# A change to a kernel

A Trainium2 kernel in raw Bass. Each change is traced through the code before it is run; then its result is given, and at the end why.

## The inputs

From the reference program:

~~~python
D_MODEL = 1024
BATCH = 1
SEQ = 256
DEPTH = 2
GRID_W = 64
CTX_LEN = 256
N_MIXERS = 2
N_MOD = 9
D_FF = 2816
GMLP_D_FF = 6 * D_MODEL
GMLP_HALF = GMLP_D_FF // 2
CHUNK = 128
GMLP_GROUPS = 8
HEAD_DIM = 128
N_HEADS = D_MODEL // HEAD_DIM
N_KV_HEADS = 2
Q_DIM = N_HEADS * HEAD_DIM
KV_DIM = N_KV_HEADS * HEAD_DIM
ROPE_THETA = 10000.0
Q_BLOCK = 128
LN_EPS = 1e-5
RMS_EPS = 1e-6
ALPHA = (2.0 * DEPTH) ** 0.25
BETA = (8.0 * DEPTH) ** -0.25
N_A = (DEPTH + 1) // 2
N_B = DEPTH // 2
EPS = 1e-6
NEG_INF = -1e30
HEAD_DIM_2 = 64
ATT_HEADS = 8
ATT_WIDTH = ATT_HEADS * HEAD_DIM_2
MOBA_BLOCK = 256
MOBA_TOPK = 3
MOBA_Q_CHUNK = 32
CONV_WIDTH = 256
CONV_GROUPS = 4
CONV_KERNEL = 31
GLA_HEADS = 4
GLA_DK = 64
GLA_DV = 64
GLA_KWIDTH = GLA_HEADS * GLA_DK
GLA_VWIDTH = GLA_HEADS * GLA_DV
GLA_GATE_RANK = 16
GLA_TAU = 16.0
GLA_CHUNK = 64
MIX_WIDTH = ATT_WIDTH + CONV_WIDTH + GLA_VWIDTH
FFN_RES = 0.5
_drawn_inputs = setup_inputs
def setup_inputs(seed=0):
    out = dict(first_inputs(seed))
    for name, value in second_inputs(seed + 1).items():
        if name != "x":
            out[name + "_2"] = value
    return out
def setup_inputs(seed=0):
    import zlib
    import numpy as np
    out = dict(_drawn_inputs(seed))
    spreads = {}
    factors = {'ctx': 4.063,
     'b_mod': 3.234,
     'gmlp_ln_g': 8.0,
     'gmlp_ln_b': 8.0,
     'gmlp_b_s': 8.0,
     'attn_q_norm': 8.0,
     'attn_k_norm': 8.0,
     'ffn1_norm_2': 5.497,
     'mix_norm_2': 3.299,
     'q_norm_2': 8.0,
     'k_norm_2': 8.0,
     'conv_b_2': 8.0,
     'conv_norm_g_2': 19.009,
     'conv_norm_b_2': 49.742,
     'gla_gate_b_2': 7.935,
     'gla_out_norm_2': 7.383,
     'ffn2_norm_2': 5.323}
    for name, (base, spread) in spreads.items():
        noise = np.random.default_rng([zlib.crc32(name.encode()), seed]).standard_normal(out[name].shape)
        drawn = base * np.exp(spread * noise) if base else spread * noise
        out[name] = __import__('jax').numpy.asarray(drawn.astype(out[name].dtype))
    for name, factor in factors.items():
        out[name] = (out[name] * factor).astype(out[name].dtype)
    return out
~~~

## The kernel

This version passes the check below. Parts that the changes do not touch are left out, as marked.

~~~python
from contextlib import ExitStack
import numpy as np
import concourse.bass as bass
from concourse import mybir
P = 128
B2 = 6
F32 = mybir.dt.float32
F32R = mybir.dt.float32r
I32 = mybir.dt.int32
ALU = mybir.AluOpType
ACT = mybir.ActivationFunctionType
AX = mybir.AxisListType
D = 1024
KD = D // P
T = 256
TT = T // P
DEPTH = 2
D_FF = 2816
KF = D_FF // P
GROUPS = (12, 10)
# ... lines 21 to 24 left out
HEADS, KV_HEADS, HD = 8, 2, 128
QKV = (HEADS + 2 * KV_HEADS) * HD
# ... lines 27 to 30 left out
ALPHA = (2.0 * DEPTH) ** 0.25
LN_EPS, RMS_EPS = 1e-5, 1e-6
NEG = -1e30
FIRST = 2
# ... lines 35 to 38 left out
def plan():
    subs = []
    for l in range(DEPTH):
        both = (0, 1)
        last = l == DEPTH - 1
        mixer = "attn" if l % 2 else "gmlp"
        subs.append(dict(block=1, layer=l, kind="ffn", part=0, streams=both, post=both))
        subs.append(dict(block=1, layer=l, kind=mixer, part=1, streams=both, post=(0,) if last else both))
        subs.append(dict(block=1, layer=l, kind="ffn", part=2, streams=(0,) if last else both,
                         post=(0,) if last else both))
# ... lines 49 to 55 stand in the diff
        ns = len(s["streams"])
        n["pre"] += ns
        n["tr"] += ns + (s["kind"] in ("attn", "mix"))
        if s["kind"] == "ffn":
            n["unit"] += KF + KF // 2
            n["inq"] += KF
# ... lines 62 to 67 stand in the diff
            n["h"] += ns * 12
            n["sg"] += ns * 12
            n["group"] += ns
        elif s["kind"] == "attn":
# ... lines 72 to 82 stand in the diff
class Items(list):
    def __init__(self, block):
        self.d, self.masked = (HD, False) if block == 1 else (M_HD, True)
        n = HEADS if block == 1 else M_HEADS
        super().__init__((h, t, (t + 1) * P if self.masked else 2 * T) for h in range(n) for t in range(TT))
# ... lines 88 to 90 left out
        self.sem, self.names, self.at = sem, names.split(), 0
# ... lines 92 to 97 left out
    def wait(self, eng, name, turn):
        eng.wait_ge(self.sem, turn * len(self.names) + self.names.index(name) + 1)
class Steps:
    def __init__(self, eng, sem, start=0):
        self.eng, self.sem, self.n, self.loop = eng, sem, start, None
    def value(self, n=None):
        n = self.n if n is None else n
        return n if self.loop is None else n + self.loop[0] * self.loop[1]
    def mark(self, ins):
        ins.then_inc(self.sem, 1)
        self.n += 1
        return self.n
    def wait(self, n):
        self.eng.wait_ge(self.sem, self.value(n))
    def link(self, ins):
        self.wait(self.mark(ins))
    def enter(self, i, each):
        self.loop = (i, each)
        self.first = self.n
    def leave(self, times):
        i, each = self.loop
        assert self.n - self.first == each, (self.n - self.first, each)
        self.n, self.loop = self.first + each * times, None
def program(nc, ins, out, subs):
    u_end = subs[-1]["n_unit"] + dict(ffn=33, gmlp=72, attn=12, mix=16)[subs[-1]["kind"]]
    with ExitStack() as ctx:
        def sb(name, shape, dt=F32):
            return ctx.enter_context(nc.sbuf_tensor(name, shape, dt))
        def sem(name):
            return ctx.enter_context(nc.semaphore(name))
        x = sb("x", [P, 2, TT, D])
# ... lines 129 to 131 left out
        mraw = sb("mraw", [P, 2, 2, D])
        acc = sb("acc", [P, 2, D])
        biasrow = sb("biasrow", [P, D])
        gate = sb("gate", [P, 2, D])
        lnp = sb("lnp", [P, 2, D])
# ... lines 137 to 141 left out
        sg = sb("sg", [P, 2, 512])
# ... lines 143 to 161 left out
        def alias(*shapes):
            with ExitStack() as a:
                return [a.enter_context(nc.sbuf_tensor(n, s, d)) for n, s, d in shapes]
        xh, xl = alias(("xh", [P, KD, 2 * T], F32R), ("xl", [P, KD, 2 * T], F32R))
        qt_t, kt_t, qeo, sc_t, kvs, sts, cg_t = alias(
            ("qt_t", [64, G_HEADS, T], F32), ("kt_t", [64, G_HEADS, T], F32), ("qeo", [64, 2, G_HEADS, T], F32),
            ("sc_t", [P, TT * G_HEADS, P], F32), ("kvs", [64, G_HEADS, 4, G_D], F32),
            ("sts", [64, G_HEADS, 3, G_D], F32), ("cg_t", [32, T], F32))
        q2, k2, tm2, ch_t, cacc, ctok, cw_t = alias(
            ("q2", [64, M_HEADS, T], F32), ("k2", [64, M_HEADS, T], F32), ("tm2", [P, 2, 1024], F32),
            ("ch_t", [P, 2, T + 32], F32), ("cacc", [P, 2, T], F32), ("ctok", [P, TT, 256], F32),
# ... lines 173 to 178 stand in the diff
                                     ("vg", [P, TT, GM_GROUP], F32), ("gm_hl", [P, 1536], F32),
                                     ("v1", [P, GM_HALF], F32), ("gb", [P, 2, GM_GROUP], F32))
        v = (v0, v1)
        ql, kvc, _, qt1, kt1, tm1 = alias(("ql", [P, TT, QKV], F32), ("kvc", [P, TT, 2 * KV_HEADS * HD], F32),
                                        ("at_z", [P, TT, D], F32), ("qt1", [P, HEADS, T], F32),
                                        ("kt1", [P, KV_HEADS, 2 * T], F32), ("tm1", [P, 2, 1280], F32))
        proj, om, gg, e1, e2, e3, kt, ke = alias(
            ("proj", [P, TT, 3072], F32), ("om", [P, TT, D], F32), ("gg", [P, TT, 256], F32),
# ... lines 187 to 189 left out
        ps = ctx.enter_context(nc.psum_tensor("ps", [P, 8, 512], F32))
# ... lines 191 to 205 left out
        w_used = sem("w_used")
        mraw_full = [sem("mraw_full0"), sem("mraw_full1")]
        mod_used = sem("mod_used")
        first_full = [sem("first_full%d" % i) for i in range(6)]
        first_used, first_bias, first_rows = sem("first_used"), sem("first_bias"), sem("first_rows")
        bias_full, bias_used = sem("bias_full"), sem("bias_used")
        cols_ready, mcol_done = sem("cols_ready"), sem("mcol_done")
# ... lines 213 to 218 stand in the diff
        tr_act, tr_dve = sem("tr_act"), sem("tr_dve")
        x_mod = sem("x_mod")
        pre_hi, pre_ready = sem("pre_hi"), sem("pre_ready")
        ssq_ready, var_ready, rstd_ready = sem("ssq_ready"), sem("var_ready"), sem("rstd_ready")
# ... lines 223 to 242 left out
        block = ctx.enter_context(nc.Block())
        def mod_of(s):
            w, b = ("w_mod", "b_mod") if s["block"] == 1 else ("ada_w_2", "ada_b_2")
            return ins[w][s["layer"]].rearrange("(p j) n -> p j n", j=KD), ins[b], 3 * D * s["part"]
        def conds(s):
            return (0, 1)[:len(s["streams"])]
        def ffn_w(s):
            l = s["layer"]
            if s["block"] == 1:
# ... lines 252 to 265 left out
        def loop(eng, n, per, body, steps=None, each=0):
# ... lines 267 to 282 left out
        @block.sync
        def _(sp):
            unit = [FIRST]
            def load_mod(s, sec, q, mu):
                w, b, off = mod_of(s)
                if q == 0:
                    sp.wait_ge(bias_used, sec + (3 * s["i"] + 1))
                    sp.dma_start(biasrow[0:1, :], b[s["layer"]:s["layer"] + 1, bass.ds(sec * D + off, D)])\
                        .then_inc(bias_full, 16)
                sp.wait_ge(mod_used, mu)
                sp.dma_start(mraw[:, q % 2], w[:, 2 * q:2 * q + 2, bass.ds(sec * D + off, D)])\
                    .then_inc(mraw_full[q % 2], 16)
            def load(u, count, halves, by_column=False):
                slot = u % 2
                sp.wait_ge(wlo_done, count)
                for half, a in enumerate(halves):
# ... lines 299 to 314 left out
            for full in wraw_full:
                sp.sem_inc(full, 16 * FIRST)
            for full in mraw_full:
                sp.sem_inc(full, 64)
            sp.sem_inc(bias_full, 32)
# ... lines 320 to 330 left out
            for n in range(8):
# ... lines 332 to 336 left out
                sp.dma_start(first_w[:, n % 6], w[:, 2 * (n % 4):2 * (n % 4) + 2, at:at + D]).then_inc(first_full[n % 6], 16)
            for s in subs:
                nxt = after(s)
# ... lines 340 to 350 left out
                elif s["kind"] == "gmlp":
# ... lines 352 to 354 left out
                    for k, c in enumerate(s["streams"]):
# ... lines 356 to 361 left out
                        def group(idx, j, i):
# ... lines 363 to 374 left out
                    sp.wait_ge(w_used, unit[0])
# ... lines 376 to 391 left out
            sp.wait_ge(x_ready, subs[-1]["n_pre"] + len(subs[-1]["streams"]) + 1)
# ... lines 393 to 395 left out
        def _(pool):
# ... lines 397 to 417 left out
            for s in subs:
# ... lines 419 to 429 left out
                if s["kind"] == "ffn":
                    m0 = 0
                    for g, n in enumerate(GROUPS):
                        pool.wait_ge(w_used, s["n_unit"] + 18 * g)
                        split_h(n, s["n_inq"] + m0, s["n_h"] + m0, T * len(s["streams"]), 0)
                        m0 += n
                elif s["kind"] == "gmlp":
                    for k, c in enumerate(s["streams"]):
                        u0, q0 = s["n_unit"] + 36 * k + 12, s["n_inq"] + 24 * k + 12
                        power()
                        def group(idx, j, i):
                            pool.wait_ge(w_used, idx * 6 + u0)
# ... lines 442 to 448 left out
                elif s["kind"] == "mix":
                    turn, l = s["n_mix"], s["layer"]
                    pool.wait_ge(x_ready, s["n_pre"] + 1)
# ... lines 452 to 487 left out
        def _(act):
            steps = Steps(act, astep)
            def split_next(u, i=0, each=0):
                slot = (u + 1) % 2
                act.wait_ge(wraw_full[slot], i * (16 * each) + 32 * ((u + 1) // 2 + 1))
                act.wait_ge(w_used, i * each + u)
# ... lines 494 to 507 left out
            act.sem_inc(whi_done, FIRST)
            act.wait_ge(wraw_full[0], 16 * FIRST + 32)
            act.activation(wh[:, 0], wraw[:, 0], ACT.Copy).then_inc(whi_done, 1)
            def prepare_half(s, k, c, source=None):
# ... lines 512 to 514 left out
                for kc in range(4):
                    last = act.activation(ptmp[:, c, kc], ps[:, kc // 2, (kc % 2) * T:(kc % 2 + 1) * T], ACT.Identity,
                                          bias=modc[:, s["i"] % 2, 0, c, kc:kc + 1], scale=prea[:, c, kc:kc + 1])
                last.then_inc(tr_act, 1)
# ... lines 519 to 524 left out
            def copies(u0, q0, to):
                def evac(idx, j, i):
                    pair = (q0 + j) % 2
                    act.wait_ge(w_used, idx + (u0 + 1))
# ... lines 529 to 543 left out
            for s in subs:
                if s["block"] == 2:
                    act.wait_ge(x_ready, s["n_pre"] + 1)
# ... lines 547 to 551 left out
                if s["kind"] == "ffn":
                    W = T * len(s["streams"])
                    m0, u0 = 0, s["n_unit"]
                    for g, n in enumerate(GROUPS):
                        q0 = s["n_inq"] + m0
                        def evac(idx, j, i):
                            pair = (q0 + j) % 2
                            act.wait_ge(w_used, idx + (u0 + 1))
                            act.wait_ge(pair_free, idx + q0)
                            act.activation(sg[:, pair, 0:W], ps[:, 2 * pair, 0:W], ACT.Silu).then_inc(sg_ready, 1)
# ... lines 562 to 565 left out
                elif s["kind"] == "gmlp":
                    for k, c in enumerate(s["streams"]):
                        u0, q0 = s["n_unit"] + 36 * k, s["n_inq"] + 24 * k
                        def gelu(idx, j, i):
                            pair = (q0 + j) % 2
                            act.wait_ge(w_used, idx + (u0 + 1))
# ... lines 572 to 574 left out
                        if k:
                            act.wait_ge(y_evac, s["n_group"] + k)
                        phase(12, u0, 4, gelu)
                        u1, q1, g1 = u0 + 12, q0 + 12, s["n_sg"] + 12 * k
                        def group(idx, j, i):
                            for q in range(3):
                                split_next(u1 + q, idx, 6)
                                act.wait_ge(w_used, idx * 6 + (u1 + q + 1))
# ... lines 583 to 634 left out
        def _(dve):
            steps = Steps(dve, vstep)
            dve.memset(st[:], 0.0).then_inc(gb_used, 1)
            dve.sem_inc(wlo_done, FIRST + 1)
            dve.sem_inc(pair_free, FIRST + 1)
            dve.sem_inc(h_ready, FIRST + 1)
            dve.sem_inc(w_used, FIRST)
            dve.sem_inc(mod_used, 2 + 8)
            steps.link(dve.memset(biasrow[:], 0.0))
            dve.sem_inc(bias_used, 1 + 2)
            def mod_unit(s, sec, q):
# ... lines 646 to 652 left out
                for jj in range(2):
                    for c in cs:
                        v = 2 if s["block"] == 2 else c
                        op = dve.scalar_tensor_tensor(out=acc[:, c], in0=mraw[:, q % 2, jj],
                                                      scalar=svec[:, v, 2 * q + jj:2 * q + jj + 1],
                                                      in1=biasrow[:] if q == jj == 0 else acc[:, c],
                                                      op0=ALU.mult, op1=ALU.add)
                    if jj == 1:
                        op.then_inc(mod_used, 1)
                    elif q == 0:
                        op.then_inc(bias_used, 1)
                        dve.wait_ge(bias_used, sec + (3 * s["i"] + 2))
                    else:
                        steps.link(op)
# ... lines 667 to 676 left out
            def phase(n, u0, per, evac=None, mods=None, marks=0):
                def body(idx, j, i, split=True):
                    if split:
                        split_next(u0 + idx) if isinstance(idx, int) else split_next(u0 + j, i, per)
                    if mods is not None:
# ... lines 682 to 685 left out
                    if mods is not None and section_done(per, j, i) is not None:
                        mod_end(mods, section_done(per, j, i))
                each = marks + (3 if mods is not None else 0)
# ... lines 689 to 693 left out
            def factors(s):
                b, nc_ = s["i"] % 2, len(conds(s))
                dve.wait_ge(mcol_done, 3 * s["i"] + 3)
                if s["block"] == 1:
                    op = dve.tensor_scalar(prea[:, 0:nc_], modc[:, b, 1, 0:nc_], 1.0, None, ALU.add)
                else:
                    dve.wait_ge(gain_full, 16 * (s["i"] - B2 + 1))
                    op = dve.scalar_tensor_tensor(out=prea[:, 0], in0=modc[:, b, 1, 0], scalar=1.0, in1=gaincol[:],
                                                  op0=ALU.add, op1=ALU.mult)
                op.then_inc(x_mod, 1)
                dve.wait_ge(x_mod, s["i"] + 1)
                if s["block"] == 2:
                    dve.sem_inc(gain_used, 1)
# ... lines 707 to 712 left out
            def prepare_half(s, k, c):
                r = s["n_tr"] + k
                dve.wait_ge(tr_done, r + 1)
                for kc in range(4, 8):
                    last = dve.tensor_scalar(ptmp[:, c, kc], ps[:, kc // 2, (kc % 2) * T:(kc % 2 + 1) * T],
                                             prea[:, c, kc:kc + 1], modc[:, s["i"] % 2, 0, c, kc:kc + 1],
                                             ALU.mult, ALU.add)
                last.then_inc(tr_dve, 1)
                dve.wait_ge(tr_dve, r + 1)
                split_input(r, c)
            def gates(s):
                dve.wait_ge(gate_ps, s["i"] + 1)
                for c in range(len(s["post"])):
# ... lines 726 to 746 stand in the diff
                for c in s["post"]:
                    for t in range(TT):
                        for half in range(2):
                            m = steps.mark(dve.bn_stats(st[:, t, half], x[:, c, t, half * 512:(half + 1) * 512]))
                    steps.wait(m)
                    for t in range(TT):
                        m = steps.mark(dve.bn_aggr(mv[:, t], st[:, t, 0:2]))
                    steps.wait(m)
                    dve.tensor_scalar(rstd[:], mv[:, :, 1], LN_EPS, None, ALU.add).then_inc(var_ready, 1)
                    n_power[0] += 1
                    dve.wait_ge(rstd_ready, n_power[0])
                    for t in range(TT):
                        m = steps.mark(dve.tensor_scalar(x[:, c, t], x[:, c, t], mv[:, t, 0:1], rstd[:, t:t + 1],
                                                         ALU.subtract, ALU.mult))
                    for k, op in enumerate((ALU.mult, ALU.add)):
                        for t in range(TT):
# ... lines 763 to 768 stand in the diff
                dve.tensor_scalar(rstd[:], rstd[:], 1.0 / D, RMS_EPS, ALU.mult, ALU.add).then_inc(var_ready, 1)
                n_power[0] += 1
                dve.wait_ge(rstd_ready, n_power[0])
                for t in range(TT):
                    m = steps.mark(dve.tensor_scalar(z[:, t], x[:, 0, t], rstd[:, t:t + 1], None, ALU.mult))
                steps.wait(m)
                dve.sem_inc(z_ready, 1)
            def head_squares(src, nh, d, to, buf):
                steps.link(dve.tensor_tensor(buf[:, 0:nh * d], src, src, ALU.mult))
                return steps.mark(dve.reduce_sum(to, buf[:, 0:nh * d].rearrange("p (h d) -> p h d", h=nh), axis=AX.X))
            def head_factors(d):
                steps.link(dve.tensor_scalar(nrm[:], nrm[:], 1.0 / d, RMS_EPS, ALU.mult, ALU.add))
                dve.sem_inc(var_ready, 1)
                n_power[0] += 1
                dve.wait_ge(rstd_ready, n_power[0])
            def norm_heads(a, nh, d, factor, gain):
                a = a.rearrange("p (h d) -> p h d", h=nh)
                steps.link(dve.tensor_tensor(a, a, factor.unsqueeze(2).broadcast_to([P, nh, d]), ALU.mult))
                steps.link(dve.tensor_tensor(a, a, gain.unsqueeze(1).broadcast_to([P, nh, d]), ALU.mult))
            def rotate_heads(a, nh, d, cos, sin, buf):
# ... lines 789 to 793 left out
                dve.tensor_tensor(b[:, 0], lo, s_, ALU.mult)
                steps.link(dve.tensor_tensor(b[:, 1], hi, s_, ALU.mult))
                dve.tensor_tensor(lo, lo, c, ALU.mult)
                steps.link(dve.tensor_tensor(hi, hi, c, ALU.mult))
                dve.tensor_tensor(lo, lo, b[:, 1], ALU.subtract)
                steps.link(dve.tensor_tensor(hi, hi, b[:, 0], ALU.add))
            def softmax_items(n0, items, to):
                def maximum(n):
                    h, t, keys = items[n]
                    dve.wait_ge(s_ps, n0 + n + 1)
                    if items.masked:
                        own = ps[:, n % 2, keys - P:keys]
                        steps.link(dve.tensor_tensor(own, own, causal, ALU.add))
                    steps.link(dve.reduce_max(negm[:, n:n + 1], ps[:, n % 2, 0:keys], axis=AX.X))
                    dve.tensor_scalar(negm[:, n:n + 1], negm[:, n:n + 1], -items.scale, None, ALU.mult)\
# ... lines 809 to 811 left out
                for n, (h, t, keys) in enumerate(items):
# ... lines 813 to 816 left out
                    steps.link(dve.reciprocal(den[:, 1, n:n + 1], den[:, 0, n:n + 1]))
                    dve.wait_ge(o_ps, n0 + n + 1)
                    dve.tensor_scalar(to[:, t, h * items.d:(h + 1) * items.d], ps[:, 4 + n % 2, 0:items.d],
                                      den[:, 1, n:n + 1], None, ALU.mult).then_inc(o_taken, 1)
# ... lines 821 to 826 left out
            def rope_tables():
                posf, k, r = cg_tok[:, 0:TT], ang[:, 0], ang[:, 1]
                steps.link(dve.tensor_copy(posf, pos[:]))
                a = tm_ang
                for t in range(TT):
                    m = steps.mark(dve.tensor_scalar(a[:, t], freqs, posf[:, t:t + 1], None, ALU.mult))
                steps.wait(m)
                steps.link(dve.tensor_scalar(k, a, 1.0 / (2 * np.pi), ROUND, ALU.mult, ALU.add))
                steps.link(dve.tensor_scalar(k, k, ROUND, None, ALU.subtract))
                for i, part in enumerate(TURN):
                    steps.link(dve.scalar_tensor_tensor(out=r, in0=k, scalar=-part, in1=r if i else a,
                                                        op0=ALU.mult, op1=ALU.add))
                steps.link(dve.tensor_scalar(k, r, np.pi / 2, None, ALU.add))
                steps.link(dve.tensor_scalar(a, k, np.pi, -2 * np.pi, ALU.is_gt, ALU.mult))
                steps.link(dve.tensor_tensor(k, k, a, ALU.add))
                steps.link(dve.tensor_scalar(ang, ang, PI_BELOW, -PI_BELOW, ALU.min, ALU.max))
                dve.sem_inc(ang_ready, 1)
# ... lines 844 to 853 left out
            for sec in range(2):
                dve.wait_ge(first_used, 4 * (sec + 1))
                dve.wait_ge(first_bias, 16)
                dve.tensor_tensor(gate[0:nc_, sec], ps[0:nc_, 4 + 2 * sec:6 + 2 * sec].rearrange("p a b -> p (a b)"),
                                  gate[0:nc_, sec], ALU.add).then_inc(first_rows, 1)
# ... lines 859 to 862 left out
            dve.sem_inc(cols_ready, 1)
            dve.sem_inc(mcol_done, 1)
            dve.sem_inc(x_ready, len(subs[0]["streams"]))
            dve.wait_ge(whi_done, FIRST + 1)
            dve.tensor_tensor(wl[:, 0], wraw[:, 0], wh[:, 0].bitcast(F32), ALU.subtract).then_inc(wlo_done, 1)
            for s in subs:
                nxt = after(s)
                factors(s)
                if s["block"] == 2:
                    root_mean_square(s)
                for k, c in enumerate(s["streams"]):
                    prepare_half(s, k, c)
                gates(s)
                if s["kind"] == "ffn":
                    W = T * len(s["streams"])
                    m0, u0 = 0, s["n_unit"]
                    for g, n in enumerate(GROUPS):
                        q0, h0 = s["n_inq"] + m0, s["n_h"] + m0
                        g0 = s["n_sg"] + m0
                        def evac(idx, j, i):
                            pair = (q0 + j) % 2
                            dve.wait_ge(sg_ready, idx + (g0 + 1))
                            dve.wait_ge(h_ready, idx + h0)
                            dve.tensor_tensor(ht[:, pair, 0:W], ps[:, 2 * pair + 1, 0:W], sg[:, pair, 0:W], ALU.mult)\
                                .then_inc(pair_free, 1)
# ... lines 888 to 894 stand in the diff
                        u0, q0 = s["n_unit"] + 36 * k, s["n_inq"] + 24 * k
                        def stats(idx, j, i):
                            dve.wait_ge(pair_free, idx + (q0 + 2))
                            for t in range(TT):
                                op = dve.bn_stats(st[:, t, bass.ds(idx, 1), :].rearrange("p a b -> p (a b)"),
                                                  v[t][:, bass.ds(idx * CW, CW)])
                            steps.mark(op)
                        phase(12, u0, 4, stats, nxt if k == 0 else None, 4)
                        steps.wait(steps.n)
                        for t in range(TT):
                            m = steps.mark(dve.bn_aggr(mv[:, t], st[:, t]))
                        steps.wait(m)
                        dve.tensor_scalar(rstd[:], mv[:, :, 1], LN_EPS, None, ALU.add).then_inc(var_ready, 1)
# ... lines 908 to 910 left out
                        def group(idx, j, i):
                            dve.wait_ge(w_used, idx * 6 + (u1 - 3))
                            dve.wait_ge(gb_full, idx * 32 + 32 * (GM_STEPS * k + 1))
                            for t in range(TT):
                                m = steps.mark(dve.tensor_scalar(vg[:, t], v[t][:, bass.ds(idx * GM_GROUP, GM_GROUP)],
                                                                 mv[:, t, 0:1], rstd[:, t:t + 1],
                                                                 ALU.subtract, ALU.mult))
                            for b, op in enumerate((ALU.mult, ALU.add)):
                                steps.wait(m)
                                for t in range(TT):
                                    m = steps.mark(dve.tensor_tensor(vg[:, t], vg[:, t], gb[:, b], op))
                            steps.wait(m)
                            dve.sem_inc(gb_used, 1)
                            dve.sem_inc(vg_ready, 1)
                            for q in range(3):
# ... lines 926 to 928 left out
                                dve.tensor_tensor(ht[:, q % 2].rearrange("p (a b) -> p a b", a=2),
                                                  ps[:, 2 * (q % 2):2 * (q % 2) + 2, T:2 * T],
                                                  sg[:, q % 2].rearrange("p (a b) -> p a b", a=2), ALU.mult)\
# ... lines 932 to 934 left out
                        loop(dve, GM_STEPS, 1, group, steps, 6)
                        dve.wait_ge(y_closed, k + 1)
                        take_y(s, (c,), 4, u0 + 36, True)
                elif s["kind"] == "attn":
                    u0, q0 = s["n_unit"], s["n_inq"]
                    steps.link(dve.memset(nrm[:], 1.0))
                    phase(6, u0, 6, None, nxt)
# ... lines 942 to 954 left out
                    AV.done("shaped", dve.memset(st[:, 0, 0], 0.0))
                    AP_.wait(dve, "heads", 0)
                    dve.tensor_copy(qt1[:, 4:8].rearrange("p a b -> p (a b)"), ps[:, 2:4].rearrange("p a b -> p (a b)"))
                    AV.done("heads", dve.tensor_copy(kt1[:, 1], ps[:, 5]))
# ... lines 959 to 965 stand in the diff
                        MV.done(name, ins_)
                        MV.wait(dve, name, turn)
                    phase(12, u0, 4, None, nxt)
                    dve.wait_ge(pair_free, q0 + 13)
# ... lines 970 to 983 left out
                    steps.link(dve.tensor_scalar(e2[:], zg, 0.0, None, ALU.min))
                    stage("absz", dve.tensor_tensor(e1[:], e2[:], e1[:], ALU.subtract))
                    MA.wait(dve, "softplus", turn)
                    steps.link(dve.tensor_tensor(gg[:], e2[:], e1[:], ALU.subtract))
                    stage("g", dve.tensor_scalar(gg[:], gg[:], 1.0 / 16.0, None, ALU.mult))
                    MA.wait(dve, "decays", turn)
                    c_q, c_k = proj[:, :, 2048:2304], proj[:, :, 2304:2560]
                    dve.scalar_tensor_tensor(out=e1[:], in0=c_q, scalar=G_D ** -0.5, in1=e1[:], op0=ALU.mult, op1=ALU.mult)
                    dve.tensor_tensor(kt[:], c_k, e2[:], ALU.mult)
                    for j in range(2):
                        op = dve.scalar_tensor_tensor(out=ke[:, j], in0=c_k, scalar=tri[:, 64 * j + 63:64 * j + 64],
                                                      in1=e3[:], op0=ALU.mult, op1=ALU.mult)
                    stage("qk", op)
                    steps.link(dve.memset(qeo[:], 0.0))
# ... lines 998 to 1007 left out
                    dve.tensor_tensor(sc_t[:], ps[:, 4:6].rearrange("p a (b c) -> p (a b) c", c=P),
                                      tri.unsqueeze(1).broadcast_to([P, TT * G_HEADS, P]), ALU.mult)
                    steps.link(dve.tensor_copy(kvs[:].rearrange("p a b c -> p (a b c)"),
                                               ps[0:64, 6:8].rearrange("p a b -> p (a b)")))
                    for n in (1, 2):
                        for h in range(G_HEADS):
                            before = kvs[:, h, 0] if n == 1 else sts[:, h, 1]
                            op = dve.scalar_tensor_tensor(out=sts[:, h, n], in0=before, scalar=decay[:, h * 4 + n:h * 4 + n + 1],
                                                          in1=kvs[:, h, n], op0=ALU.mult, op1=ALU.add)
                        steps.link(op)
# ... lines 1018 to 1020 left out
                    steps.link(dve.tensor_copy(o_c, ps[:, 0:2, 0:256]))
# ... lines 1022 to 1028 left out
                    stage("oc", dve.tensor_tensor(o_c, o_c, gg[:], ALU.mult))
                    MA.wait(dve, "sig", turn)
                    stage("h", dve.tensor_tensor(e2[:], e2[:], proj[:, :, 1536:1792], ALU.mult))
# ... lines 1032 to 1047 left out
                    for tap in range(CONV_K):
                        for cc in range(2):
                            w, b = cw_t[:, cc, tap:tap + 1], cw_t[:, cc, CONV_K:CONV_K + 1]
                            src = ch_t[:, cc, tap:tap + T]
                            if tap == 0:
                                m = steps.mark(dve.tensor_scalar(cacc[:, cc], src, w, b, ALU.mult, ALU.add))
                            else:
                                steps.wait(m - 1)
                                op = dve.scalar_tensor_tensor(out=cacc[:, cc], in0=src, scalar=w, in1=cacc[:, cc],
                                                              op0=ALU.mult, op1=ALU.add)
                                m = steps.mark(op)
                    steps.wait(m)
                    dve.sem_inc(MV.sem, 1)
# ... lines 1061 to 1063 left out
                    steps.link(dve.tensor_copy(ctok[:].rearrange("p a b -> p (a b)"), ps[:, 6]))
                    grp = ctok[:].rearrange("p t (g c) -> p (t g) c", c=64)
                    for g in range(8):
                        m = steps.mark(dve.bn_stats(hst[:, g], grp[:, g]))
                    steps.wait(m)
                    for g in range(8):
                        m = steps.mark(dve.bn_aggr(hmv[:, g], hst[:, g]))
                    steps.wait(m)
                    steps.link(dve.tensor_scalar(hrs, hmv[:, :, 1], RMS_EPS, None, ALU.add))
                    dve.sem_inc(var_ready, 1)
                    n_power[0] += 1
                    steps.link(dve.tensor_tensor(grp, grp, hmv[:, :, 0:1].broadcast_to([P, 8, 64]), ALU.subtract))
                    dve.wait_ge(rstd_ready, n_power[0])
                    stage("stats", dve.tensor_tensor(grp, grp, hrs.unsqueeze(2).broadcast_to([P, 8, 64]), ALU.mult))
                    for j, op in enumerate((ALU.mult, ALU.add)):
                        last = dve.tensor_tensor(ctok[:], ctok[:], conv_norm[:, j].unsqueeze(1).broadcast_to([P, TT, 256]), op)
                        if j == 0:
                            steps.link(last)
# ... lines 1082 to 1091 stand in the diff
                return (w_hi, x_hi), (w_lo, x_hi), (w_hi, x_lo)
            def columns(s, sec):
                pe.wait_ge(mod_used, sec * 4 + (12 * s["i"] + 6))
                for c in conds(s):
                    for k in range(KD):
# ... lines 1097 to 1099 left out
            def gate_rows(s):
                pe.wait_ge(mcol_done, 3 * s["i"] + 3)
                pe.wait_ge(y_evac, s["n_group"])
                for c in range(len(s["post"])):
# ... lines 1104 to 1107 left out
            def transposes(s):
                for k, c in enumerate(s["streams"]):
                    r = s["n_tr"] + k
                    pe.wait_ge(x_ready, s["n_pre"] + k + 1)
                    if s["block"] == 2:
# ... lines 1113 to 1115 left out
                    src = x[:, c] if s["block"] == 1 else z
# ... lines 1117 to 1123 left out
            def features(slot, bank, r, tokens, width):
                for k in range(KD):
                    at = slice(k * CW + r * P, k * CW + (r + 1) * P)
                    for p, (a, b) in enumerate(parts(wh[:, slot, at], wl[:, slot, at], xh[:, k, tokens], xl[:, k, tokens])):
                        m = pe.matmul(ps[:, bank, 0:width], a, b, start=k == p == 0, stop=k == KD - 1 and p == 2)
                return m
            def features_phase(n, u0, q0, width, per, mods=None):
                def body(idx, j, i):
# ... lines 1132 to 1134 left out
                    for r in range(2):
                        m = features(slot, 2 * pair + r, r, slice(0, width), width)
                    m.then_inc(w_used, 1)
                    if mods is not None and section_done(per, j, i) is not None:
                        columns(mods, section_done(per, j, i))
                loop(pe, n, per, body)
            def tokens_phase(n, u0, q0, c, per, mods=None):
                def body(idx, j, i):
# ... lines 1143 to 1145 left out
                    for t in range(TT):
                        at = slice(c * T + t * P, c * T + (t + 1) * P)
                        for k in range(KD):
                            w = slice(k * CW, (k + 1) * CW)
                            for p, (b, a) in enumerate(parts(wh[:, slot, w], wl[:, slot, w], xh[:, k, at], xl[:, k, at])):
                                m = pe.matmul(ps[:, 2 * pair + t, 0:CW], a, b, start=k == p == 0,
                                              stop=k == KD - 1 and p == 2)
                    m.then_inc(w_used, 1)
                    if mods is not None and section_done(per, j, i) is not None:
                        columns(mods, section_done(per, j, i))
                loop(pe, n, per, body)
            def out_unit(u, count, width, bank0, chunk0, ready, start=False, stop=False, halves=None):
# ... lines 1158 to 1160 left out
                for t in range(width // P):
                    for kk in range(2):
                        at = slice((chunk0 + kk) * width + t * P, (chunk0 + kk) * width + (t + 1) * P)
                        x_hi, x_lo = halves(chunk0 + kk, t) if halves else (hh[:, at], hl[:, at])
                        for half in range(2):
                            w = slice(kk * D + half * 512, kk * D + (half + 1) * 512)
# ... lines 1167 to 1172 stand in the diff
                    for at in range(0, 512, P):
                        m = pe.matmul(ps[:, b, at:at + P], zeros[:], zeros[:], start=start and at == 0, stop=not start,
                                      skip_group_check=True)
                return m
            def out_phase(n, u0, width, bank0, ready, halves=None):
                for i in range(n):
                    out_unit(u0 + i, u0 + i, width, bank0, 2 * i, lambda: ready(i), i == 0, i == n - 1, halves)
            def input_halves(chunk, t):
                return tuple(w[:, chunk, t * P:(t + 1) * P] for w in (xh, xl))
            def attention(n0, items, q, k, v):
# ... lines 1183 to 1190 left out
                for n, (h, t, keys) in enumerate(items):
# ... lines 1192 to 1194 left out
                    for a in range(0, keys, P):
                        m = pe.transpose(ps[:, 2 + n % 2, a:a + P], sg[:, n % 2, a:a + P], ident[:])
# ... lines 1197 to 1214 left out
            cs = slice(2, 3) if subs[0]["block"] == 2 else slice(0, 2)
            nc_ = len(conds(subs[0]))
            for n in range(8):
                sec, q = divmod(n, 4)
# ... lines 1219 to 1225 left out
            for sec in range(2):
                pe.wait_ge(first_rows, sec + 1)
                for kc in range(KD):
                    m = pe.transpose(ps[:, 2 + sec, nc_ * kc:nc_ * (kc + 1)], gate[0:nc_, sec, kc * P:(kc + 1) * P],
# ... lines 1230 to 1233 left out
            for s in subs:
                nxt = after(s)
                gate_rows(s)
                transposes(s)
                pe.wait_ge(pre_ready, 2 * (s["n_tr"] + len(s["streams"])))
                if s["kind"] == "ffn":
                    W = T * len(s["streams"])
                    both = W == 2 * T
                    m0, u0 = 0, s["n_unit"]
                    for g, n in enumerate(GROUPS):
                        if both:
                            pe.wait_ge(y_evac, s["n_group"] + g)
                        features_phase(n, u0, s["n_inq"] + m0, W, 2 if g else 4, None if g else nxt)
                        pe.wait_ge(pair_free, s["n_inq"] + m0 + n + 1)
                        pe.wait_ge(y_evac, s["n_group"] + g)
                        if g == 0 and nxt:
                            pe.wait_ge(mcol_done, 3 * s["i"] + 6)
                        out_phase(n // 2, u0 + n, W, 0 if both else 4,
# ... lines 1252 to 1254 left out
                elif s["kind"] == "gmlp":
                    for k, c in enumerate(s["streams"]):
# ... lines 1257 to 1259 left out
                        pe.wait_ge(y_evac, s["n_group"] + k)
# ... lines 1261 to 1264 left out
                        def group(idx, j, i):
                            for q in range(3):
# ... lines 1267 to 1273 left out
                                for r in range(2):
                                    m = 2 * q + r
                                    g = idx * 2 + m // 3
                                    for t in range(TT):
# ... lines 1278 to 1281 left out
                                        last = pe.matmul(to, ones[0:1, :], bsrow[:, bass.ds(g * P, P)],
                                                         start=False, stop=True)
                                last.then_inc(w_used, 1)
# ... lines 1285 to 1415 left out
def kernel(**inputs):
# ... lines 1417 to 1421 left out
    ins = {n: nc.dram_tensor(f"in_{n}", a.shape, mybir.dt.from_np(a.dtype), kind="ExternalInput").ap()
# ... lines 1423 to 1427 left out
~~~

## The check

Each version is built for the chip and then run in the instruction-level simulator with its race detector on. The run must end, and the outputs must be finite and agree with the reference within bounds. A version can fail by a data race, a semaphore race, a deadlock, NaN or inf, wrong values, a read of memory that it has not written, or a refusal by the build. The simulator fills memory that was never written with NaN and refuses most reads of bytes that still belong to an earlier tile. The race detector takes semaphore waits and drains, with what follows from them, as order. Queue order serves between TensorE's matmuls and transposes, except in the row-tile case below; on another engine it does not order a compute instruction's write after an earlier compute instruction's read, whatever the distance. It also counts as data races, when nothing orders them, two engines on one PSUM bank and 32-partition quadrant, reads included; two matmuls from different row tiles of one tiling mode into one bank and quadrant; and two Pool instructions in which different Q7 cores both read or both write the same 16 partitions, the cores being counted from each operand's start partition. A wait on an engine's compute instruction covers its earlier compute instructions. Most reads of SBUF or PSUM bytes last written under another tensor's name are refused, padding included.

## Change 1, to the kernel above

~~~diff
--- before.py
+++ after.py
@@ -49,7 +49,7 @@
     for l in range(DEPTH):
         for part, kind in enumerate(("ffn", "mix", "ffn")):
             subs.append(dict(block=2, layer=l, kind=kind, part=part, streams=(0,), post=(0,)))
-    n = dict(unit=FIRST, inq=FIRST, h=FIRST, sg=0, group=0, pre=0, tr=0, item=0, mix=0)
+    n = dict(unit=FIRST, inq=FIRST, h=FIRST, sg=0, group=0, pre=0, tr=0, item=0, mix=0, tile=0)
     for i, s in enumerate(subs):
         s["i"] = i
         s.update({"n_" + k: v for k, v in n.items()})
@@ -62,6 +62,7 @@
             n["h"] += KF
             n["sg"] += KF
             n["group"] += len(GROUPS)
+            n["tile"] += len(GROUPS) * (TT * ns - 1)
         elif s["kind"] == "gmlp":
             n["unit"] += ns * 36
             n["inq"] += ns * 24
@@ -72,11 +73,13 @@
             n["unit"] += 6 + 2 + 4
             n["inq"] += 8
             n["group"] += 1
+            n["tile"] += TT - 1
             n["item"] += HEADS * TT
         else:
             n["unit"] += 12 + 4
             n["inq"] += 12
             n["group"] += 1
+            n["tile"] += TT - 1
             n["item"] += M_HEADS * TT
             n["mix"] += 1
     return subs
@@ -173,6 +176,9 @@
             ("cw_t", [P, 2, 32], F32))
         sb("place_of_inputs", [P, 2 * KD * 2 * T])
         hh, hl = alias(("hh", [P, 12 * 512], F32R), ("hl", [P, 12 * 512], F32R))
+        _, zt0, _, zt1 = alias(("hh_", [P, 10 * 512], F32), ("zt0", [P, D], F32),
+                               ("hl_", [P, 10 * 512], F32), ("zt1", [P, D], F32))
+        zt = (zt0, zt1)
         first_w, = alias(("first_w", [P, 6, 2, D], F32))
         ptmp, z = alias(("ptmp", [P, 2, KD, T], F32), ("z", [P, TT, D], F32))
         _, v0, vg, _, v1, gb = alias(("gm_hh", [P, 1536], F32), ("v0", [P, GM_HALF], F32),
@@ -213,6 +219,7 @@
         gate_ps = sem("gate_ps")
         pair_free = sem("pair_free")
         sg_ready, h_ready = sem("sg_ready"), sem("h_ready")
+        y_tile = sem("y_tile")
         y_evac = sem("y_evac")
         x_ready, z_ready = sem("x_ready"), sem("z_ready")
         tr_done = sem("tr_done")
@@ -726,21 +733,27 @@
                     op = dve.tensor_scalar(gate[:, c], ps[:, 4 + 2 * c:6 + 2 * c].rearrange("p a b -> p (a b)"),
                                            0.5 if s["kind"] == "ffn" else 1.0, None, ALU.mult)
                 steps.link(op)
-            def take_y(s, streams, bank0, u, first):
-                dve.wait_ge(w_used, u)
-                for k, c in enumerate(streams):
-                    for t in range(TT):
-                        b = bank0 + 4 * k + 2 * t
-                        m = steps.mark(dve.tensor_tensor(z[:, t], ps[:, b:b + 2].rearrange("p a b -> p (a b)"),
-                                                         gate[:, c], ALU.mult))
-                    for t in range(TT):
-                        steps.wait(m - 1 + t)
-                        op = dve.scalar_tensor_tensor(out=x[:, c, t], in0=x[:, c, t],
-                                                      scalar=ALPHA if first and s["block"] == 1 else 1.0,
-                                                      in1=z[:, t], op0=ALU.mult, op1=ALU.add)
-                        m2 = steps.mark(op)
-                    steps.wait(m2)
-                dve.sem_inc(y_evac, 1)
+            def take_y(s, streams, bank0, u, first, tiles=None):
+                n = TT * len(streams)
+                if tiles is None:
+                    dve.wait_ge(w_used, u)
+                for i in range(n):
+                    k, t = divmod(i, TT)
+                    c = streams[k]
+                    if tiles is not None and i < n - 1:
+                        dve.wait_ge(y_tile, tiles + i + 1)
+                    elif tiles is not None:
+                        dve.wait_ge(w_used, u)
+                    b = bank0 + 2 * i
+                    if i >= TT:
+                        steps.wait(last)
+                    steps.link(dve.tensor_tensor(zt[t][:], ps[:, b:b + 2].rearrange("p a b -> p (a b)"), gate[:, c], ALU.mult))
+                    if i == n - 1:
+                        dve.sem_inc(y_evac, 1)
+                    last = steps.mark(dve.scalar_tensor_tensor(
+                        out=x[:, c, t], in0=x[:, c, t], scalar=ALPHA if first and s["block"] == 1 else 1.0,
+                        in1=zt[t][:], op0=ALU.mult, op1=ALU.add))
+                steps.wait(last)
             n_power = [0]
             def layer_norm(s):
                 dve.wait_ge(ln_full, 32 * (s["i"] + 1))
@@ -763,6 +776,7 @@
                             steps.wait(m - 1)
                             m = steps.mark(dve.tensor_tensor(x[:, c, t], x[:, c, t], lnp[:, k], op))
                     steps.wait(m)
+                    dve.sem_inc(x_ready, 1)
                 dve.sem_inc(ln_used, 1)
             def root_mean_square(s):
                 dve.wait_ge(ssq_ready, TT * (s["i"] - B2 + 1))
@@ -888,7 +902,8 @@
                         phase(n, u0, 2 if g else 4, evac, None if g else nxt)
                         phase(n // 2, u0 + n, 2)
                         u0 += n + n // 2
-                        take_y(s, s["post"], 0 if W == 2 * T else 4, u0, g == 0)
+                        take_y(s, s["post"], 0 if W == 2 * T else 4, u0, g == 0,
+                               s["n_tile"] + g * (W // P - 1) if g or W == T else None)
                         m0 += n
                 elif s["kind"] == "gmlp":
                     for k, c in enumerate(s["streams"]):
@@ -959,7 +974,7 @@
                     softmax_items(s["n_item"], Items(1), z)
                     copy_output(s["n_tr"] + 2)
                     phase(4, u0 + 8, 2)
-                    take_y(s, (0,), 4, u0 + 12, True)
+                    take_y(s, (0,), 4, u0 + 12, True, s["n_tile"])
                 elif s["kind"] == "mix":
                     u0, q0, turn = s["n_unit"], s["n_inq"], s["n_mix"]
                     def stage(name, ins_):
@@ -1082,10 +1097,11 @@
                     stage("o_conv", last)
                     copy_output(s["n_tr"] + 1)
                     phase(4, u0 + 12, 2)
-                    take_y(s, (0,), 4, u0 + 16, True)
+                    take_y(s, (0,), 4, u0 + 16, True, s["n_tile"])
                 if s["block"] == 1:
                     layer_norm(s)
-                dve.sem_inc(x_ready, len(nxt["streams"]) if nxt else 1)
+                else:
+                    dve.sem_inc(x_ready, 1)
         @block.tensor
         def _(pe):
             def parts(w_hi, w_lo, x_hi, x_lo):
@@ -1167,6 +1183,8 @@
                             for p, (b, a) in enumerate(parts(wh[:, slot, w], wl[:, slot, w], x_hi, x_lo)):
                                 m = pe.matmul(ps[:, bank0 + 2 * t + half], a, b, start=start and kk == p == 0,
                                               stop=stop and kk == 1 and p == 2, skip_group_check=not start and not stop)
+                    if stop and t < width // P - 1:
+                        m.then_inc(y_tile, 1)
                 m.then_inc(w_used, 1)
             def add_zero(banks, start):
                 for b in banks:
~~~

### Trace

1. The hunks in order.
 - `plan`: a counter `tile`, raised by `len(GROUPS) * (TT * ns - 1)` for ffn and by `TT - 1` for attn and mix.
 - Alias group: `hh_`, `zt0`, `hl_`, `zt1` over the bytes of `hh`/`hl`.
 - New semaphore `y_tile`.
 - `take_y`: per-tile waits, products into `zt[t]` instead of `z[:, t]`, `y_evac` raised before the last x update.
 - `layer_norm`: `x_ready` raised once per stream.
 - Three `take_y` calls pass `tiles`.
 - End of sub: only block 2 raises `x_ready` there.
 - `out_unit`: `y_tile` raised on the last matmul of each tile but the last, in the stop unit.

2. Addresses, in bytes per partition from the start of the alias region. `hh` is 0..24576 and `hl` is 24576..49152. `hh_` takes 20480, so `zt0` is 20480..24576; `hl_` runs to 45056 and `zt1` is 45056..49152. The total equals the old 49152, so no space grows. One semaphore is added to the 256 on the core, of which some are reserved; the printed list is below that.

3. Does `zt` overwrite hidden halves that TensorE still reads? For W = 512 a chunk is 512 columns. Group 0 uses chunks 0..11, and 10 and 11 are exactly the `zt` bytes. There `tiles` is None (`g or W == T` is false), so `dve.wait_ge(w_used, u)` comes before the first write. Group 1 has 10 chunks, columns 0..5119, ending at 20480: disjoint. For W = 256, 12 chunks end at column 3072. GpSimd's group 1 split also stays in chunks 0..9. Disjoint in every case but group 0 at W = 512, where the wait on `w_used` orders the write.

4. Counts of `y_tile`. W = 512: `width // P` is 4, so 3 increments per group and 6 per sub; plan gives 2*(2*2-1) = 6. Group 1 waits `n_tile + 3 + i + 1`: +4, +5, +6 for i = 0, 1, 2, and `w_used` for i = 3. W = 256: 1 per group; plan gives 2, waits +1 and then +2. attn and mix: `take_y(s, (0,), 4, ...)` waits `n_tile + 1`, plan adds 1. Their TensorE calls are left out; `out_unit` with width 256 and stop gives 1. gmlp passes no tiles and waits on `y_closed`; `add_zero` ends its banks. Its `out_unit` call is left out, so whether it leaves stop false is not visible, though `y_closed` points that way. Only TensorE raises `y_tile` in the printed lines, with the increment on the matmul itself. The Trainium skill's TensorE page says matmuls complete in program order, so the increment at half 1, kk 1, p 2 covers both banks of the tile.

5. PSUM banks. `b = bank0 + 2 * i` equals the old `bank0 + 4k + 2t`. While VectorE reads banks 0,1 (i = 0), TensorE writes 2..7. At i = 2 the read is banks 4,5 and the write is 6,7. No bank is shared. For W = 256, VectorE reads 4,5 while 6,7 are written.

6. Is `y_evac` too early? The last product is `steps.link`ed, so its PSUM read has completed before `dve.sem_inc(y_evac, 1)`. What remains reads `zt` and x. TensorE's waiters write PSUM. ScalarE waits `y_evac` before gelu for k = 1 and writes `v0`/`v1`. With `GM_HALF` = 3072, `v0` is 6144..18432 and `v1` is 30720..43008; neither meets `zt`. The old `z` did meet `v0`, so moving to `zt` is what allows the earlier increment.

7. Do `vg` and `gb` collide? With `GM_GROUP` = 768, `vg` is 18432..24576 and `gb` is 43008..49152, so `zt0` lies in `vg` and `zt1` in `gb`. `vg` is written by VectorE, and TensorE's reads of it end before the `w_used`/`y_closed` waits. `gb` is loaded by DMA. Could the load for k = 1, step 0 land during `take_y` of k = 0, since `gb_used` is already high enough after step 3? The load lines (363 to 374) are left out. If the load sits in `group`, SP has first issued the 12 input units of k = 1, each behind `sp.wait_ge(wlo_done, count)`; the late ones need VectorE splits made in `phase(12, u0, 4, ...)` after `take_y` has ended with `steps.wait(last)`. The same chain covers the load for k = 0 against the preceding ffn. A prefetch outside `group` would race; none is printed.

8. VectorE's own hazards. Product i = 0 is linked, then x is updated from `zt0`. i = 1 writes `zt1`. i = 2 rewrites `zt0`, preceded by `steps.wait(last)` at update 1, which covers update 0. i = 3 rewrites `zt1` after waiting update 2. The function ends with `steps.wait(last)`, so x, `zt` and `gate` are settled for what follows. Each product has one PSUM input, and all operands start at partition 0.

9. Other names over the `zt` bytes. attn: `at_z` is 16384..24576, and TensorE transposes it before `copy_output`, ahead of the out units; `tm1` (36864..47104) is scratch. mix: `proj` 0..24576 and the e/k buffers above it are consumed before the out units, and the first `y_tile` fires only in the last of these. Are stale names read afterwards? `hh` chunks 10 and 11 are rewritten by the next ffn's split, `z` by `root_mean_square` or softmax, `gb` by DMA, `proj` by the copies. No printed read meets bytes last named `zt` except `zt`'s own.

10. `x_ready` totals. Block 1 raises `len(post)`, formerly `len(nxt["streams"])`. Layer 0 and the first ffn of layer 1: 2 and 2. attn of layer 1: post (0,), next streams (0,): 1 and 1. Last ffn of block 1: 1, next block 2: 1. Block 2: 1 each, the last included, matching SP's final `n_pre + 1 + 1`.

11. Early `x_ready` for stream 0: TensorE may transpose `x[:, 0]` into banks 0..3 while VectorE normalises `x[:, 1]`. All PSUM reads of `take_y` are over, and `x[:, 0]` is finished by `steps.wait(m)`. ScalarE's `prepare_half` then needs `prea`, which `factors` writes later behind `x_mod`; its wait is in lines left out, but `factors` also followed the old `x_ready`, so that earlier increment never ordered it. `ptmp` (0..16384) does not touch `zt`. No wait cycle arises: stream 1's normalisation needs only the power step, which precedes the next sub's work.

12. Weighing: every printed count agrees and every overlap is closed. The riskiest new access is the write of `zt1` inside `gb`, closed by `wlo_done` in SP's order if the load sits in `group`. The next is reading banks during the stop unit, closed by `y_tile` on the tile's last matmul. The forecast is a pass, with the unseen `gb` load as the main reserve.

Verdict before the run: it passes the check (chance of passing: 84 in 100).

### Result

The version passed the check.

## Why change 1 passed

A near version read memory that it had not written, or went out of bounds:

~~~text
RuntimeError: Attempt to read data for sbuf tensor hh (id: 57) accessed memory that's potentially conflicting with
  - z (line 167, 
~~~

From that version to this one:

~~~diff
--- before.py
+++ after.py
@@ -177,4 +177,7 @@
         sb("place_of_inputs", [P, 2 * KD * 2 * T])
         hh, hl = alias(("hh", [P, 12 * 512], F32R), ("hl", [P, 12 * 512], F32R))
+        _, zt0, _, zt1 = alias(("hh_", [P, 10 * 512], F32), ("zt0", [P, D], F32),
+                               ("hl_", [P, 10 * 512], F32), ("zt1", [P, D], F32))
+        zt = (zt0, zt1)
         first_w, = alias(("first_w", [P, 6, 2, D], F32))
         ptmp, z = alias(("ptmp", [P, 2, KD, T], F32), ("z", [P, TT, D], F32))
@@ -745,10 +748,10 @@
                     if i >= TT:
                         steps.wait(last)
-                    steps.link(dve.tensor_tensor(z[:, t], ps[:, b:b + 2].rearrange("p a b -> p (a b)"), gate[:, c], ALU.mult))
+                    steps.link(dve.tensor_tensor(zt[t][:], ps[:, b:b + 2].rearrange("p a b -> p (a b)"), gate[:, c], ALU.mult))
                     if i == n - 1:
                         dve.sem_inc(y_evac, 1)
                     last = steps.mark(dve.scalar_tensor_tensor(
                         out=x[:, c, t], in0=x[:, c, t], scalar=ALPHA if first and s["block"] == 1 else 1.0,
-                        in1=z[:, t], op0=ALU.mult, op1=ALU.add))
+                        in1=zt[t][:], op0=ALU.mult, op1=ALU.add))
                 steps.wait(last)
             n_power = [0]
@@ -900,5 +903,6 @@
                         phase(n // 2, u0 + n, 2)
                         u0 += n + n // 2
-                        take_y(s, s["post"], 0 if W == 2 * T else 4, u0, g == 0, s["n_tile"] + g * (W // P - 1))
+                        take_y(s, s["post"], 0 if W == 2 * T else 4, u0, g == 0,
+                               s["n_tile"] + g * (W // P - 1) if g or W == T else None)
                         m0 += n
                 elif s["kind"] == "gmlp":
~~~

The weakest place is the product buffer of `take_y`, now written while TensorE still runs the stop unit. The code's layout puts `z` at bytes 16384..24576, over `hh` chunks 8 to 11 at width 512. In the near version every ffn group passed `tiles`. In group 0 the stop unit reads chunks 10 and 11, and `z[:, 1]` (20480..24576) is written after the second tile. In group 1 it reads chunks 8 and 9 (16384..20480), and `z[:, 0]` is written after the first. Later tiles then read `hh` bytes that carry the name `z`. The message names `hh` and `z` but is cut before giving the group; group 0, met first, is likely.

Two edits close this. The aliases `zt0` and `zt1` take the top 4096 bytes of `hh` and `hl`, which group 1's 10 chunks do not reach. `s["n_tile"] + g * (W // P - 1) if g or W == T else None` keeps group 0 at width 512 behind `dve.wait_ge(w_used, u)`, after its last read. At width 256, 12 chunks end at byte 12288, clear of `zt`. The rule on reading another tensor's bytes comes from the stated check and the message. Tile order rests on the TensorE page: matmuls complete in program order.

The trace in hindsight. The forecast was right. Step 3 decided it: the overlap of `zt` with chunks 10 and 11, the `None` for group 0, and the 10 chunks of group 1.

Step 6 is false in "so moving to `zt` is what allows the earlier increment". When `y_evac` rises, the link on the last product has already covered the update from the t = 0 buffer. Only the t = 1 buffer is still to be read, and `z[:, 1]` at 20480..24576 lies above `v0`, which ends at 18432.

Step 12 ranks the `gb` load first; the near run shows that the `hh` overlap was the real danger.

Step 7 rested on left-out load lines, and steps 4, 6, 9 and 11 partly on left-out lines. The pass settles these doubts for the simulator only; the chip is not run.

To carry over. When a consumer starts per tile instead of after the whole phase, check its scratch buffer against the operand chunks that the last unit still reads, for each group size and width.
